# A change to a kernel

A Trainium2 kernel in raw Bass. Each change is traced through the code before it is run; then its result is given, and at the end why.

## The inputs

From the reference program:

~~~python
D_MODEL = 1024
BATCH = 1
SEQ = 512
DEPTH = 2
CHUNK = 64
SB_HEADS = 4
SB_HEAD_DIM = 64
SB_BLOCK = 128
GDN_HEADS = 4
GDN_HEAD_DIM = 128
GDN_CONV = 4
SC_WIDTH = 256
SC_CONV = 3
D_FF = 2816
PLE_DIM = 256
LN_EPS = 1e-5
NORM_EPS = 1e-6
ALPHA = (2 * DEPTH) ** 0.25
BETA = (8 * DEPTH) ** -0.25
SB_WIDTH = SB_HEADS * SB_HEAD_DIM
GDN_WIDTH = GDN_HEADS * GDN_HEAD_DIM
MIX_WIDTH = SB_WIDTH + GDN_WIDTH + SC_WIDTH
OFF_SB = 3 * SB_WIDTH
OFF_GDN_QKV = OFF_SB + 3 * GDN_WIDTH
OFF_GDN_Z = OFF_GDN_QKV + GDN_WIDTH
OFF_GDN_A = OFF_GDN_Z + GDN_HEADS
OFF_GDN_B = OFF_GDN_A + GDN_HEADS
IN_COLS = OFF_GDN_B + 3 * SC_WIDTH
HEAD_DIM = 128
N_MEM_TOK = 256
MEM_HEADS = 4
MEM_W = MEM_HEADS * HEAD_DIM
A_GROUPS = ((128, 1), (512, 4), (2048, 16))
N_A_GROUPS = len(A_GROUPS)
A_HEADS = 8
A_W = A_HEADS * HEAD_DIM
B_Q_HEADS = 8
B_KV_HEADS = 2
B_GROUP = B_Q_HEADS // B_KV_HEADS
B_W = B_Q_HEADS * HEAD_DIM
B_KV_W = B_KV_HEADS * HEAD_DIM
MIX_W = A_W
BRANCH_W = MIX_W + MEM_W
def setup_inputs(seed=0):
    out = dict(first_inputs(seed))
    for name, value in second_inputs(seed + 1).items():
        if name != "x":
            out[name + "_2"] = value
    return out
def setup_inputs(seed=0):
    import zlib
    import numpy as np
    out = dict(_drawn_inputs(seed))
    spreads = {}
    factors = {'gdn_norm_w': 8.0,
     'ple_b_gate': 8.0,
     'norm_g_2': 8.0,
     'mem_norm_g_2': 8.0,
     'mem_qn_g_2': 8.0,
     'mem_kn_g_2': 8.0,
     'qn_a_2': 8.0,
     'kn_a_2': 8.0,
     'qn_b_2': 8.0,
     'kn_b_2': 8.0}
    for name, (base, spread) in spreads.items():
        noise = np.random.default_rng([zlib.crc32(name.encode()), seed]).standard_normal(out[name].shape)
        drawn = base * np.exp(spread * noise) if base else spread * noise
        out[name] = __import__('jax').numpy.asarray(drawn.astype(out[name].dtype))
    for name, factor in factors.items():
        out[name] = (out[name] * factor).astype(out[name].dtype)
    return out
~~~

## The kernel

This version passes the check below. Parts that the changes do not touch are left out, as marked.

~~~python
from collections import namedtuple
from contextlib import ExitStack, contextmanager
import numpy as np
import concourse.bass as bass
from concourse import mybir
P = 128
S = 512
D = 1024
DC = D // P
DEPTH = 2
FF = 2816
FFC = FF // P
HEADS = 4
# ... lines 14 to 17 left out
NT = S // P
# ... lines 19 to 25 left out
SB_SCALE = 64 ** -0.5
# ... lines 27 to 50 left out
M_ONES, M_IDENT, M_UPPER, M_SUFFIX, M_DIAG, M_CAUSAL, M_LEVEL = range(7)
# ... lines 52 to 74 left out
    at, u = {}, 0
# ... lines 76 to 86 left out
def build(nc, T):
    g = Chip()
    with ExitStack() as ctx:
        at = [(nc.sbuf_base + 31) // 32 * 32]
        def place(name, shape, dt, where=None):
            size = int(np.prod(shape[1:])) * (2 if dt == BF16 else 4)
            off = at[0] if where is None else where
            t = nc.alloc_sbuf_tensor_at(name, list(shape), dt, offset=off)
            if where is None:
# ... lines 96 to 106 left out
        g.mat, _ = place("mat", (P, N_MAT, P), F32)
# ... lines 108 to 120 left out
        g.PR = over("proj_rest", (P, 16, S), F32, 24)
        g.AB = over("ab", (P, S), F32, 56)
        g.VT = over("sb_v_tok", (P, 4, 256), F32, 58)
        g.ZS = over("sb_z", (P, 2, 1280), F32, 62)
        g.SP = over("sb_softplus", (P, 2, 1280), F32, 72)
# ... lines 126 to 166 left out
        g.ps = ctx.enter_context(nc.psum_tensor("ps", [P, 8, S], F32))
        g.flat = g.ps[:, :, :].rearrange("p b n -> p (b n)")
        names = """out_done const_landed arena_landed ple_landed mem_landed mem_stored hi_ready lo_ready unit_done consts_done
# ... lines 170 to 172 left out
            sbvt_done sbv_copied z_mm zs_done ln_done sp_done sphi_done splo_done suf_done arg_done att_done sbo_done
# ... lines 174 to 184 left out
        block.sync(lambda sp: sync_program(nc, sp, g, T))
# ... lines 186 to 263 left out
def between(ops):
    out, held = [], []
    for op in ops:
        if isinstance(op, (Sum, Pair)):
            held.append(op)
        elif isinstance(op, Unit):
# ... lines 270 to 282 left out
    at = 1024 + S * (e % 3)
# ... lines 284 to 289 left out
    return R_A <= r < R_MEM[1] or r >= R_B
def rms_of(g, r, width):
    return g.RS[:, r % 2, 0:width] if width == N_MEM else g.ps[:, 2, :]
FAST = (R_MEM[0] + 7, R_A + 23, R_B + 1)
def parts(r):
    return r + 1 - sum(f <= r for f in FAST)
def square_cols(r, width):
    return slice(r % 2 * N_MEM, r % 2 * N_MEM + N_MEM) if width == N_MEM else slice(0, width)
def normed(g, r):
    if r in range(R_MEM[0], R_MEM[0] + 8) or r in range(R_MEM[1], R_MEM[1] + 8):
        t = r % 8
        return g.MK[:, t, :] if t < 4 else g.MQ[:, t - 4, :]
    if r < R_MEM[1]:
# ... lines 303 to 309 stand in the diff
def qk_tiles(v):
# ... lines 311 to 319 stand in the diff
SB_LEN = (512, 384, 256, 128)
def mixer_norm(l):
    return 4 * l + 1
def blocks(x, lev, side):
    return x.rearrange("p (q two b) -> p q two b", two=2, b=2 ** lev)[:, :, side, :]
def packed(x, lev):
    return x.rearrange("p (q b) -> p q b", b=2 ** lev)
SUMS = DC - 1
HALF = S // 2
HALVES = (slice(0, HALF), slice(HALF, S))
LAST = DC - 1
def late(n):
    return (6, 7) if n % 2 else (7,)
# ... lines 333 to 384 left out
def sync_program(nc, sp, g, T):
    s = g.s
    w = T["weights"]
    def load(k, u, wait):
        src = w[u, :, :]
        if wait is not None:
            sp.wait_ge(s.lo_ready, wait)
        sp.dma_start(g.raw[:, k, :], src).then_inc(g.raw_landed[k], 16)
    for u in range(RING):
        load(u, u, None)
        for j in range(4 * u, 4 * u + 4) if u < 2 else ():
            sp.dma_start(g.Y[:, j, :], T["x_t"][:, j, :]).then_inc(g.x_landed[j], 16)
    sp.dma_start(g.vec[:, :], T["vecs"]).then_inc(s.const_landed, 16)
    sp.dma_start(g.mat[:, :, :], T["mats"]).then_inc(s.const_landed, 16)
    sp.dma_start(g.MEM[:, :, :], T["mem_t"]).then_inc(s.mem_landed, 16)
    with sp.Fori(1, N_UNITS // RING) as i:
        for k in range(RING):
            src = w[bass.ds(sp.snap(i * RING + k), 1), :, :].rearrange("a p n -> p (a n)")
            sp.wait_ge(s.lo_ready, i * RING + (k - RING + 1))
            sp.dma_start(g.raw[:, k, :], src).then_inc(g.raw_landed[k], 16)
    for u in range(N_UNITS // RING * RING, N_UNITS):
        load(u % RING, u, u - RING + 1)
    for n, j in enumerate(OUT_BANKS):
        sp.wait_ge(s.y_done, Y_TAIL + 8 + n + 1)
        sp.dma_start(T["out"][:, j, :], g.Y[:, j, :]).then_inc(s.out_landed, 16)
    sp.wait_ge(s.out_landed, 16 * DC)
def pool_program(nc, pool, g, T):
# ... lines 412 to 430 left out
        cols = square_cols(r, width)
        pool.wait_ge(s.sqhi_done, parts(r))
        pool.tensor_tensor(g.SQ[:, 0, cols], g.T[:, 0, cols], g.SQ[:, 1, cols], ALU.subtract).then_inc(s.sqlo_done, 1)
    at = 0
# ... lines 435 to 443 left out
    for i in range(2):
# ... lines 445 to 448 left out
        for op in PLANS[i]:
            if isinstance(op, Unit) and op.r is not None and op.r not in FAST:
# ... lines 451 to 454 left out
def act_program(nc, act, g, T):
    s, ps, flat = g.s, g.ps, g.flat
    link = Link(act, s.act_link)
    fn = nc.scalar.activation
    eps_ffn, eps_ln, eps_rms, one = (g.small[:, 15, k:k + 1] for k in range(4))
# ... lines 460 to 481 left out
    def square(n, j, half=None):
        cols = slice(0, S) if half is None else HALVES[half]
        if j >= 2:
            act.wait_ge(s.sqsum_done, summed(n, j - 2))
        if half is None:
# ... lines 487 to 490 left out
    def inv_sqrt(out, src, scale, eps, sem):
        link(fn(out, src, ACT.Ln, scale=scale, bias=eps))
        fn(out, out, ACT.Exp, scale=-0.5).then_inc(sem, 1)
    def mean_square(n, half):
        act.wait_ge(s.stat_done, stat(n, half, 1))
        total, _ = norm_bank(g, n, half)
        fn(g.T[:, 0, HALVES[half]], total, ACT.Square, scale=1.0 / D).then_inc(s.mean_sq, 1)
    def deviation(n, half, eps):
# ... lines 499 to 501 left out
        link(fn(log, g.T[:, 6, HALVES[half]], ACT.Ln, bias=eps))
        act.wait_ge(s.centre_done, by_half(n, half, 1))
        fn(rstd, log, ACT.Exp, scale=-0.5).then_inc(s.std_done, 1)
    def x_rstd(i, part):
# ... lines 506 to 508 left out
        link(fn(log, total, ACT.Ln, scale=1.0 / D, bias=eps_rms))
        fn(rstd, log, ACT.Exp, scale=-0.5).then_inc(s.std_done, 1)
    def norm(n, eps, units, gates=None, middle=None):
        if n == 0:
            act.wait_ge(s.const_landed, 32)
            fn(g.ones[:, :], g.mat[:, M_ONES, :], ACT.Copy).then_inc(s.ones_done, 1)
            fn(g.suffix[:, :], g.mat[:, M_SUFFIX, :], ACT.Copy).then_inc(s.ones_done, 1)
# ... lines 516 to 519 left out
        def late_part(half):
            for j in late(n):
                if gates is not None:
# ... lines 523 to 531 left out
        for half in range(2):
            cols = HALVES[half]
            for j in range(DC):
                z, shift = norm_slot(g, n, j), vec("ln_b", 8 * n + j)
                act.wait_ge(s.norm_done, by_half(n, half, j))
                if n == 7:
                    if j >= 5:
                        act.wait_ge(s.rsum_done, rsum(0, half, j - 5))
                    fn(rms_square(g, 0, half, j), z, ACT.Square, bias=shift).then_inc(s.rsq_done, 1)
                else:
                    fn(g.XH[:, j, cols], z, ACT.Identity, bias=shift).then_inc(s.xhi_done, 1)
                fn(g.Y[:, j, cols], z, ACT.Identity, bias=shift).then_inc(s.x_done, 1)
# ... lines 544 to 548 left out
                if half == 0:
# ... lines 550 to 558 left out
                    if j == 7:
                        if n < 7:
                            next_unit()
                        if middle is not None:
                            middle()
        assert not units
    def x_square(j):
# ... lines 566 to 568 left out
        elif j >= 3:
# ... lines 570 to 623 left out
        norm(n, eps_ffn, [w0 + 12, w0 + 13, w0 + 14], None, arena if c % 2 else None)
    def mix_hi(m, k, chunk, src):
        fn(g.XH[:, chunk, :], src, ACT.Copy).then_inc(s.mixhi_done, 1)
    def mixer(m):
        u0 = BASE[f"mix{m}"]
        for v in range(29):
            if v == 28:
                act.preload_act_table(ACT.Silu)
                act.wait_ge(s.unit_done, u0 + 29)
            for t in qk_tiles(v):
                if t >= 3:
                    act.wait_ge(s.qkn_done, 8 * m + t - 2)
# ... lines 636 to 642 stand in the diff
            for t in qk_tiles(v):
                r = g.T[:, 4 + t % 3, :]
                act.wait_ge(s.ss_done, 8 * m + t + 1)
                inv_sqrt(r, ps[:, t % 3, :], 1.0, eps_rms, s.ssr_done)
            if v == V_DECAY - 1:
                act.wait_ge(s.gcol_done, m + 1)
                fn(g.small[:, 7, :], g.small[:, 5, :], ACT.Exp).then_inc(s.egc_done, 1)
            if V_DECAY <= v < V_DECAY + NT:
                n = v - V_DECAY
                act.wait_ge(s.gb_mm, 4 * m + n + 1)
                fn(g.EG[:, n, :], ps[:, 0, :], ACT.Exp).then_inc(s.eg_done, 1)
                act.wait_ge(s.dec_in, 4 * m + n + 1)
                link(fn(g.T[:, 4, :], g.T[:, 4, :], ACT.Exp))
                fn(g.T[:, 5, :], g.T[:, 5, :], ACT.Exp).then_inc(s.dec_out, 1)
            if v >= V_TURN:
                n = v - V_TURN
                for k in range(n, NT) if n == 2 else range(n, min(n, 1) + 1):
                    weights = g.small[:, 6, 4 * k:4 * k + 4]
                    act.wait_ge(s.kd_in, 4 * m + k + 1)
                    link(fn(weights, weights, ACT.Exp))
                act.wait_ge(s.kt_done, 4 * m + n + 1)
                for h in range(HEADS):
                    ins = fn(g.KD[:, n, h * P:(h + 1) * P], ps[:, 6, h * P:(h + 1) * P], ACT.Copy,
                             scale=g.small[:, 6, 4 * n + h:4 * n + h + 1])
                ins.then_inc(s.kd_done, 1)
            if v == V_VT:
                act.wait_ge(s.sbvt_done, m + 1)
                fn(g.VT[:, :, :].rearrange("p c d -> p (c d)"), flat[:, 6 * S:8 * S], ACT.Copy)\
                    .then_inc(s.sbv_copied, 1)
            if v == V_SBO:
                act.wait_ge(s.sbo_done, 4 * m + 4)
# ... lines 674 to 691 stand in the diff
            if v == V_GATES:
                act.wait_ge(s.gates_in, m + 1)
                link(fn(g.small[:, 2, :], g.small[:, 0, :], ACT.Abs))
                link(fn(g.small[:, 2, :], g.small[:, 2, :], ACT.Exp, scale=-1.0))
                link(fn(g.small[:, 2, :], g.small[:, 2, :], ACT.Ln, bias=one))
                link(fn(g.small[:, 4, :], g.small[:, 1, :], ACT.Exp, scale=-1.0))
                fn(g.small[:, 8, 0:4], vec("a_log", 4 * m, 4), ACT.Exp).then_inc(s.gates_out, 1)
            if v in (16, 19):
                act.preload_act_table(ACT.Silu)
                for t in range(0, 8) if v == 16 else range(8, 12):
                    act.wait_ge(s.proj_evac, 29 * m + V_CONV + t + 1)
                    fn(g.CV[:, t, :], g.CV[:, t, :], ACT.Silu).then_inc(s.cvs_done, 1)
# ... lines 704 to 711 left out
        for e in range(m * (STEPS - NT), (m + 1) * (STEPS - NT)):
# ... lines 713 to 724 left out
            if j in (11, 13):
                k = (j - 11) // 2
                act.wait_ge(s.proj_evac, 29 * m + V_SC + 5 + k)
                mix_hi(m, 2 + k, 6 + k, g.PR[:, 12 + k, :])
            if j in (15, 18, 21, 24):
                k = j // 3 - 5
                act.wait_ge(s.proj_evac, 29 * m + V_Z + k + 1)
                fn(g.PR[:, k, :], g.PR[:, k, :], ACT.Silu).then_inc(s.z_done, 1)
# ... lines 733 to 756 left out
    def ple(l):
# ... lines 758 to 763 left out
        for j in range(early(n)):
# ... lines 765 to 772 left out
            fn(g.T[:, 4 + j % 2, :], ps[:, j % 4, :], ACT.Sigmoid, bias=vec("ple_b", 8 * l + j))\
# ... lines 774 to 778 left out
        def gate(j, half):
# ... lines 780 to 785 left out
            link(fn(out, ps[:, LATE_BANK[3][j, half], 0:HALF], ACT.Exp, scale=-1.0,
                    bias=g.small[:, 12, 8 * l + j:8 * l + j + 1]))
            link(fn(out, out, ACT.Ln, bias=one))
            fn(out, out, ACT.Exp, scale=-1.0).then_inc(s.sig_done, 1)
# ... lines 790 to 797 left out
        cols = square_cols(r, width)
# ... lines 799 to 807 left out
    def qk_rstd(r, width=S):
# ... lines 809 to 812 left out
        link(fn(log, ps[:, 2, square_cols(r, width)], ACT.Ln, scale=1.0 / P, bias=eps_rms))
        fn(rms_of(g, r, width), log, ACT.Exp, scale=-0.5).then_inc(s.qrs_done, 1)
    flat_t = g.T[:, :, :].rearrange("p a b -> p (a b)")
    def group_b(op):
        e0, n, k = op
        if 2 <= k <= n + 1:
# ... lines 819 to 822 left out
            fn(flat_t[:, 2560:2560 + width], flat[:, 6 * S:6 * S + width], ACT.Copy).then_inc(s.ptc_done, 1)
        if k < n:
# ... lines 825 to 827 left out
            fn(prob_b(flat_t, e), ps[:, 4 + e % 2, 0:ATT_WIDTH[att_kind(e)[0]]], ACT.Exp,
               bias=g.small[:, 9, e % 2:e % 2 + 1], accum_out=g.small[:, 10, e % 2:e % 2 + 1]).then_inc(s.p_done, 1)
    def group(op):
# ... lines 831 to 834 left out
        if 1 <= k <= n:
# ... lines 836 to 840 left out
            fn(flat_t[:, 2560:2560 + width], flat[:, 6 * S:6 * S + width], ACT.Copy).then_inc(s.ptc_done, 1)
        if k < n:
# ... lines 843 to 850 left out
            fn(buf, src, ACT.Exp, scale=-1.0 if kind == "a" else 1.0, bias=g.small[:, 9, e % 2:e % 2 + 1],
# ... lines 852 to 923 left out
    def ahead(h):
        if h < AHEAD:
# ... lines 926 to 929 left out
            link(fn(out, g.G[:, h, :], ACT.Exp, scale=-1.0))
            link(fn(out, out, ACT.Ln, bias=one))
            fn(out, out, ACT.Exp, scale=-1.0).then_inc(s.osig_done, 1)
        if 2 <= h < AHEAD + 2:
            gated_hi(1, h - 2)
    def attend(i):
        def item(op):
            if isinstance(op, Group):
                group(op)
            elif isinstance(op, Pair):
# ... lines 940 to 943 left out
        after = None
        for op in PLANS[i]:
            if not isinstance(op, Unit):
                item(op)
                if after is not None:
                    ahead(after)
                after = None
            else:
# ... lines 952 to 954 left out
                if op.r is not None:
# ... lines 956 to 1003 left out
def dve_program(nc, dve, g, T):
    s, ps, flat = g.s, g.ps, g.flat
    link = Link(dve, s.dve_link)
    v = nc.vector
    ones, ident, upper = g.mat[:, M_ONES, :], g.mat[:, M_IDENT, :], g.mat[:, M_UPPER, :]
# ... lines 1009 to 1012 left out
    def over_heads(x):
        return x.unsqueeze(1).broadcast_to([P, 4, P])
    def over_cols(k, n):
        return g.small[:, k, 4 * n:4 * n + 4].unsqueeze(2).broadcast_to([P, 4, P])
    def small4(k):
        return g.small[:, k, :].rearrange("p (n h) -> p n h", h=4)
    def add_up(acc, sq, j, sem, count):
        if j == 0:
            v.tensor_copy(acc, sq).then_inc(sem, 1)
        else:
            v.tensor_tensor(acc, acc, sq, ALU.add).then_inc(sem, 1)
        dve.wait_ge(sem, count)
    def sum_y(n, j, half=None):
        cols = slice(0, S) if half is None else HALVES[half]
        if half is None:
# ... lines 1028 to 1031 left out
    def sum_sq(n, j, half=None):
        cols = slice(0, S) if half is None else HALVES[half]
# ... lines 1034 to 1038 left out
    def norm(n, write, middle=None):
# ... lines 1040 to 1048 left out
        def variance(half):
# ... lines 1050 to 1052 left out
            link(v.scalar_tensor_tensor(out=var, in0=squares, scalar=1.0 / D, in1=g.T[:, 0, HALVES[half]],
# ... lines 1054 to 1057 left out
        def centre(half, j):
            if j < DC:
                total, _ = norm_bank(g, n, half)
                y = g.Y[:, j, HALVES[half]]
                v.scalar_tensor_tensor(out=y, in0=total, scalar=-1.0 / D, in1=y, op0=ALU.mult, op1=ALU.add)\
# ... lines 1063 to 1072 left out
        def low(half, j):
            if n < 7:
# ... lines 1075 to 1077 left out
                v.scalar_tensor_tensor(out=g.XL[:, j, cols], in0=norm_slot(g, n, j), scalar=vec("ln_b", 8 * n + j),
                                       in1=g.XH[:, j, cols], op0=ALU.add, op1=ALU.subtract).then_inc(s.xlo_done, 1)
        late_part(0)
        variance(0)
        for half in range(2):
            dve.wait_ge(s.std_done, 2 * n + half + 1)
            for j in range(DC):
# ... lines 1085 to 1092 left out
                if half and j == 3 and middle is not None:
                    middle()
            low(half, DC - 1)
    def ffn(c, n):
# ... lines 1097 to 1135 left out
        def write(j, half=None):
            cols = slice(0, S) if half is None else HALVES[half]
            src, ready = (ps[:, j, :], s.y_done) if half is None else \
                (ps[:, LATE_BANK[0][j, half], 0:HALF], s.ylate_done)
            v.scalar_tensor_tensor(out=g.Y[:, j, cols], in0=g.Y[:, j, cols], scalar=2 * ALPHA, in1=src,
                                   op0=ALU.mult, op1=ALU.add).then_inc(ready, 1)
# ... lines 1142 to 1160 left out
    def mixer(m):
        u0 = BASE[f"mix{m}"]
        def convolve(t, src):
            def tap(d):
                return vec("conv", 48 * m + 12 * (3 - d) + t)
            link(v.tensor_scalar(g.CV[:, t, :], src, tap(0), None, ALU.mult))
            for d in (1, 2, 3):
                ins = v.scalar_tensor_tensor(out=g.CV[:, t, d:S], in0=src[:, 0:S - d], scalar=tap(d),
                                             in1=g.CV[:, t, d:S], op0=ALU.mult, op1=ALU.add)
                if d < 3:
                    link(ins)
            ins.then_inc(s.proj_evac, 1)
        def short_conv(k, src):
            t, c = k // 2 % 2, g.PR[:, 10 + 3 * (k // 2 % 2), :]
            h = g.PR[:, 12 + 2 * t, :]
# ... lines 1176 to 1183 left out
            link(v.tensor_scalar(h, c, tap(0), None, ALU.mult))
            for d in (1, 2):
                link(v.scalar_tensor_tensor(out=h[:, d:S], in0=c[:, 0:S - d], scalar=tap(d), in1=h[:, d:S],
                                            op0=ALU.mult, op1=ALU.add))
        def gate_short(t, src):
            v.tensor_tensor(g.PR[:, 12 + t, :], g.PR[:, 12 + 2 * t, :], src, ALU.mult).then_inc(s.proj_evac, 1)
        def decays(n):
# ... lines 1191 to 1196 left out
            link(v.tensor_tensor(heads(diff), heads(diff), over_cols(5, n), ALU.subtract))
            v.tensor_tensor(heads(t4), heads(diff), over_heads(g.mat[:, M_CAUSAL, :]), ALU.min)
# ... lines 1199 to 1201 left out
            link(v.tensor_tensor(g.M[:, n, :], ps[:, 1, :], t5, ALU.mult))
            link(v.tensor_tensor(heads(g.M[:, n, :]), heads(g.M[:, n, :]), over_cols(4, n), ALU.mult))
            v.tensor_tensor(g.QKM[:, n, :], ps[:, 2, :], t4, ALU.mult).then_inc(s.m_done, 1)
            dve.wait_ge(s.m_done, e + 1)
        def coupling(j):
            lev = j // NT
            mask, src, out = g.mat[:, M_LEVEL + lev, :], g.M[:, j % NT, :], g.C[:, j % 2, :]
            if j >= 2:
                dve.wait_ge(s.xmat_done, m * STEPS + j - 1)
            if lev:
                b = 2 ** lev
                mask = blocks(mask, lev, 0).unsqueeze(1).broadcast_to([P, 4, 64 // b, b])
# ... lines 1214 to 1224 left out
        def step(j):
# ... lines 1226 to 1233 left out
                    .then_inc(s.e_done, 1)
            else:
                bank, lev = 4 + 2 * (k % 2), j // NT
                part = blocks(g.E[:, k, :], lev, 1)
                dve.wait_ge(s.e_done, m * STEPS + j - NT + 1)
                dve.wait_ge(s.ymat_done, m * (STEPS - NT) + j - NT + 1)
                v.tensor_tensor(part, part, packed(ps[:, bank, 0:2 * P], lev), ALU.subtract).then_inc(s.e_done, 1)
            if j in (8, 10):
                mix_low(m, j // 2 - 4, j // 2 - 4, sb_out(g, j // 2 - 4))
            if j in (12, 14):
                mix_low(m, j // 2 - 4, j // 2, g.PR[:, 6 + j // 2, :])
        for w in range(29):
# ... lines 1246 to 1252 stand in the diff
                    .then_inc(s.splo_done, 1)
            dve.wait_ge(s.unit_done, u0 + w + 1)
            src = ps[:, mix_bank(w), :]
            if w == 0:
                v.tensor_copy(g.AB[0:8, :], src[0:8, :]).then_inc(s.proj_evac, 1)
            elif V_CONV <= w < V_SC:
                convolve(w - V_CONV, src)
            elif V_SC <= w < V_SC + 4:
                short_conv(w - V_SC, src)
            elif V_SC + 4 <= w < V_Z:
                gate_short(w - V_SC - 4, src)
            else:
                k = w - V_SB + 4 if w < V_CONV else w - V_Z
                v.tensor_copy(g.PR[:, k, :], src).then_inc(s.proj_evac, 1)
            if w == SB_START:
                dve.wait_ge(s.ab_t, m + 1)
                ab = ps[:, 7, 0:32].rearrange("p (n c) -> p n c", c=8)
# ... lines 1270 to 1294 stand in the diff
                    .then_inc(s.arg_done, 1)
            if w == V_GATES + 1:
                dve.wait_ge(s.gates_out, m + 1)
                ga, sp, gg, beta = (g.small[:, k, :] for k in (0, 2, 3, 4))
                link(v.scalar_tensor_tensor(out=sp, in0=ga, scalar=0.0, in1=sp, op0=ALU.max, op1=ALU.add))
                link(v.tensor_tensor(small4(2), small4(2),
                                     g.small[:, 8, 0:4].unsqueeze(1).broadcast_to([P, 4, 4]), ALU.mult))
                v.tensor_scalar(gg, sp, -1.0, None, ALU.mult).then_inc(s.g_done, 1)
                link(v.tensor_scalar(beta, beta, 1.0, None, ALU.add))
                link(v.reciprocal(beta, beta))
                dve.wait_ge(s.g_done, m + 1)
                for n in range(NT):
                    v.tensor_tensor(heads(g.T[:, n, :]), over_heads(upper), over_cols(3, n), ALU.mult)\
# ... lines 1308 to 1312 left out
            if w == V_DECAY - 1:
# ... lines 1314 to 1318 left out
                link(v.tensor_tensor(g.small[:, 7, :], g.small[:, 7, :], g.small[:, 4, :], ALU.mult))
# ... lines 1320 to 1338 left out
        def gated(n):
# ... lines 1340 to 1342 left out
            v.scalar_tensor_tensor(out=g.CV[:, 0:4, cols], in0=heads(ps[:, 2, :]), scalar=vec("gnorm", m),
                                   in1=g.PR[:, 0:4, cols], op0=ALU.mult, op1=ALU.mult).then_inc(s.ogate_done, 1)
# ... lines 1345 to 1355 left out
        for n in range(NT):
            e = 4 * m + n
            cols = slice(n * P, (n + 1) * P)
            if n:
                dve.wait_ge(s.ks_done, 3 * m + n)
                link(v.tensor_tensor(heads(g.TM[:, :]), heads(ps[:, 0, :]), over_cols(7, n), ALU.mult))
# ... lines 1362 to 1370 left out
            elif n < NT - 1:
                decay = heads(g.EG[:, n, :])[:, :, P - 1:P].broadcast_to([P, 4, P])
                dve.wait_ge(s.s_done, 3 * m + n)
                link(v.tensor_tensor(heads(g.SD[:, :]), heads(g.ST[:, n % 2, :]), decay, ALU.mult))
                dve.wait_ge(s.o_mm, e)
                dve.wait_ge(s.ds_mm, 3 * m + n + 1)
                v.tensor_tensor(g.ST[:, (n + 1) % 2, :], g.SD[:, :], ps[:, 3, :], ALU.add).then_inc(s.s_done, 1)
# ... lines 1378 to 1384 left out
        def write(j, half=None):
            cols = slice(0, S) if half is None else HALVES[half]
            src, ready = (ps[:, OUT_BANK[j % 4], :], s.y_done) if half is None else \
                (ps[:, LATE_BANK[1][j, half], 0:HALF], s.ylate_done)
            v.scalar_tensor_tensor(out=g.Y[:, j, cols], in0=g.Y[:, j, cols], scalar=ALPHA, in1=src,
                                   op0=ALU.mult, op1=ALU.add).then_inc(ready, 1)
# ... lines 1391 to 1403 left out
    def ple(l):
# ... lines 1405 to 1408 left out
        def write(j, half=None):
            cols = slice(0, S) if half is None else HALVES[half]
            proj = ps[:, 4 + j % 4, cols] if half is None else g.PP[:, j - 6, cols]
            link(v.tensor_tensor(g.T[:, 6, cols], g.T[:, 4 + j % 2, cols], proj, ALU.mult))
            v.scalar_tensor_tensor(out=g.Y[:, j, cols], in0=g.Y[:, j, cols], scalar=ALPHA, in1=g.T[:, 6, cols],
                                   op0=ALU.mult, op1=ALU.add).then_inc(s.y_done if half is None else s.ylate_done, 1)
# ... lines 1415 to 1440 left out
    def memory_norm(i):
        dve.wait_ge(s.mem_std, 1)
        def rest(j):
# ... lines 1444 to 1446 left out
        for j in range(DC):
# ... lines 1448 to 1451 left out
            if j >= 1:
                rest(j - 1)
        rest(DC - 1)
    def qk_raw(r, u, out, bank, width=S, at=0):
# ... lines 1456 to 1464 left out
    def qk_rope(r, u):
# ... lines 1466 to 1482 left out
        if r < R_MEM[1]:
            link(v.stream_shuffle(partner, g.TR[0:32, :], [(i + 16) % 32 for i in range(32)]))
        v.tensor_tensor(x[0:n, :], x[0:n, :], partner, ALU.add).then_inc(s.qraw_done, 1)
# ... lines 1486 to 1501 left out
    def group_b(op):
        e0, n, k = op
        if 1 <= k <= n:
# ... lines 1505 to 1507 left out
            link(v.reciprocal(den, den))
# ... lines 1509 to 1518 left out
    def group(op):
# ... lines 1520 to 1524 left out
        if k < n:
# ... lines 1526 to 1530 left out
            if kind == "a":
                dve.wait_ge(s.pt_mm, e - 1)
                v.tensor_tensor_reduce(buf, flat[:, 4 * S:4 * S + width], g.MASK[:, c, :], -1.0, -2 * MASKED, ALU.add,
# ... lines 1534 to 1540 left out
        if k < n:
            dve.wait_ge(s.p_done, e + 1)
            link(v.reciprocal(den, den))
# ... lines 1544 to 1549 left out
        cols = X_PARTS[i][part]
# ... lines 1551 to 1594 left out
    def ahead(h):
        if h < AHEAD:
# ... lines 1597 to 1599 left out
            link(v.tensor_tensor(o, o, g.G[:, h, :], ALU.mult))
# ... lines 1601 to 1615 left out
    def attend(i):
        dve.wait_ge(s.arena_landed, 16 * ARENA_LANDED[i])
        def item(op):
            if isinstance(op, Group):
                group(op)
            elif isinstance(op, Pair):
# ... lines 1622 to 1625 left out
        after = None
        for op in PLANS[i]:
            if not isinstance(op, Unit):
                item(op)
                if after is not None:
                    ahead(after)
                after = None
            else:
# ... lines 1634 to 1647 left out
                elif op.r is not None and roped(op.r):
                    qk_rope(op.r, op.u)
                elif op.r is not None and (i or op.kind != "mem_k"):
# ... lines 1651 to 1657 left out
    def tail(i):
# ... lines 1659 to 1664 left out
        for half in range(2):
# ... lines 1666 to 1670 left out
            for n in range(4):
# ... lines 1672 to 1676 left out
                v.tensor_tensor(g.Y[:, j, :], g.Y[:, j, :], ps[:, j, :], ALU.add).then_inc(s.y_done, 1)
# ... lines 1678 to 1699 left out
def pe_program(nc, pe, g, T):
    s, ps, flat = g.s, g.ps, g.flat
    mm = nc.tensor.matmul
    ones, ident = g.mat[:, M_ONES, :], g.mat[:, M_IDENT, :]
    def weight(u):
        return g.wh[:, u % RING, :], g.wl[:, u % RING, :]
    def tile(u0, i, out, xh, xl, mid=(), joins=None, suffix=None):
        wh, wl = weight(u0)
        pe.wait_ge(s.lo_ready, i * RING + (u0 + 1))
        for kc in range(DC):
# ... lines 1710 to 1712 left out
            if kc == DC // 2 and suffix is not None:
                suffix_sums(suffix)
            if kc == DC // 2 and joins is not None:
# ... lines 1716 to 1764 left out
        per = chunks // 2
# ... lines 1766 to 1798 left out
        cols = HALVES[half]
# ... lines 1800 to 1832 left out
    def stats(n, half):
        cols = HALVES[half]
# ... lines 1835 to 1840 left out
        mm(squares, ones, g.T[:, 1, cols], start=False, stop=False, skip_group_check=True)
# ... lines 1842 to 1844 left out
        mm(squares, ones, g.T[:, 2 + LAST % 2, cols], start=False, stop=True, skip_group_check=True)\
# ... lines 1846 to 1885 left out
    def suffix_sums(e):
        pe.wait_ge(s.ones_done, 2)
        pe.wait_ge(s.splo_done, e + 1)
        for c in range(NT):
            for c2 in range(c, NT):
                at, cols = SB_OFF[c] + (c2 - c) * P, slice(SB_OFF[c2], SB_OFF[c2] + SB_LEN[c2])
                out, sums = flat[:, at:at + SB_LEN[c2]], g.suffix[:, :] if c2 == c else g.ones[:, :]
                mm(out, sums, g.SPH[:, cols], start=c2 == c, stop=False, skip_group_check=True)
                ins = mm(out, sums, g.SPL[:, e % 2, cols], start=False, stop=c2 == NT - 1, skip_group_check=True)
        ins.then_inc(s.suf_done, 1)
    def join_x(m, j):
# ... lines 1897 to 1902 left out
                ins = mm(ps[:, k, c], g.C[:, j % 2, c], blocks(g.E[:, k, 2 * pair * P:2 * (pair + 1) * P], lev, 1),
                         start=True, stop=True)
        else:
            for h in range(HEADS):
                c = slice(h * P, (h + 1) * P)
                ins = nc.tensor.transpose(ps[:, k, c], g.C[:, j % 2, c], ident)
        ins.then_inc(s.xmat_done, 1)
    def mixer(m):
        u0 = BASE[f"mix{m}"]
        first_tiles(mixer_norm(m), u0, [ps[:, b, :] for b in range(3)])
        for v in range(3, 29):
            bank = mix_bank(v)
# ... lines 1915 to 1921 stand in the diff
                pe.wait_ge(s.proj_evac, 29 * m + SB_START)
                for n in range(NT):
                    ins = nc.tensor.transpose(ps[:, 7, 8 * n:8 * n + 8], g.AB[0:8, n * P:(n + 1) * P],
                                              ident[0:8, 0:8])
                ins.then_inc(s.ab_t, 1)
            if v == V_VT:
                pe.wait_ge(s.proj_evac, 29 * m + V_CONV)
                pe.wait_ge(s.gates_in, m + 1)
                for c in range(NT):
                    for t in range(2):
# ... lines 1932 to 1955 stand in the diff
                else:
                    pe.wait_ge(s.arg_done, 4 * m + 4)
                pe.wait_ge(s.qksq_done, 8 * m + t + 1)
                mm(ps[:, t % 3, :], ones, g.T[:, 4 + t % 3, :], start=True, stop=True).then_inc(s.ss_done, 1)
            if v == V_DECAY - 1:
                pe.wait_ge(s.g_done, m + 1)
                pe.wait_ge(s.ssr_done, 8 * m + 6)
                mm(ps[:, 2, 0:16], g.mat[:, M_UPPER, :], g.small[:, 3, :], start=True, stop=True)\
                    .then_inc(s.gcol_mm, 1)
            if V_DECAY <= v < V_DECAY + NT:
                n = v - V_DECAY
                cols = slice(n * P, (n + 1) * P)
                if n == 0:
# ... lines 1969 to 1975 left out
                for h in range(HEADS):
                    mm(ps[:, 1, h * P:(h + 1) * P], g.CV[:, 4 + h, cols], g.CV[:, 4 + h, cols],
                       start=True, stop=True)
                for h in range(HEADS):
# ... lines 1980 to 1982 left out
            if v >= V_TURN:
# ... lines 1984 to 1990 left out
                for h in range(HEADS):
# ... lines 1992 to 1995 left out
                for h in range(HEADS):
# ... lines 1997 to 2044 left out
        for n in range(NT):
            e, cols = 4 * m + n, slice(n * P, (n + 1) * P)
            if n:
                state = g.ST[:, n % 2, :]
                pe.wait_ge(s.s_done, 3 * m + n)
                for h in range(HEADS):
# ... lines 2051 to 2056 left out
            for h in range(HEADS):
# ... lines 2058 to 2065 left out
            if n < NT - 1:
                for h in range(HEADS):
# ... lines 2068 to 2073 left out
            for h in range(HEADS):
# ... lines 2075 to 2128 left out
    def value_unit(u, v, kks, width, hi, lo, cols, banks, mid=(), freed=None, after=None):
        wh, wl = weight(u)
        pe.wait_ge(s.lo_ready, u + 1)
        order = range(len(cols)) if after is None else (0, 1, 3, 2)
        end = (v + 1) * kks == DC and len(cols) == NT
        for i, t in enumerate(order):
# ... lines 2135 to 2137 left out
            if after is not None:
                pe.wait_ge(*((s.qraw_done, after), (s.qsq_done, after + 1), (s.qk_done, after + 1),
                             (s.qraw_done, after + 1))[banks[t]])
            if v == 0 and freed is not None:
# ... lines 2142 to 2173 left out
    def group_b(op):
        e0, n, k = op
        if 2 <= k <= n + 1:
# ... lines 2177 to 2180 left out
            for b in range(ATT_WIDTH[att_kind(e)[0]] // P):
                ins = nc.tensor.transpose(flat[:, 6 * S + b * P:6 * S + (b + 1) * P], p[:, b * P:(b + 1) * P], ident)
            ins.then_inc(s.pt_mm, 1)
        if k >= 3:
# ... lines 2185 to 2189 left out
            for b, blk in enumerate(blocks):
                ins = mm(ps[:, 7, 0:P], blk, flat_t[:, 2560 + b * P:2560 + (b + 1) * P], start=b == 0,
                         stop=b == len(blocks) - 1)
            ins.then_inc(s.o_mm2, 1)
        if k < n:
# ... lines 2195 to 2197 left out
            for q, key, at, width in scores(e):
                ins = mm(flat[:, 4 * S + at:4 * S + at + width], q, key, start=True, stop=True)
            ins.then_inc(s.s_mm, 1)
    def group(op):
# ... lines 2202 to 2205 left out
        if 1 <= k <= n:
# ... lines 2207 to 2213 left out
            for b in range(ATT_WIDTH[att_kind(e)[0]] // P):
                ins = nc.tensor.transpose(flat[:, 6 * S + b * P:6 * S + (b + 1) * P],
                                          flat_t[:, at + b * P:at + (b + 1) * P], ident)
            ins.then_inc(s.pt_mm, 1)
        if k >= 2:
# ... lines 2219 to 2229 left out
            for b, blk in enumerate(blocks):
                ins = mm(out, blk, flat_t[:, 2560 + b * P:2560 + (b + 1) * P], start=b == 0,
                         stop=b == len(blocks) - 1)
            ins.then_inc(s.o_mm2, 1)
        if k < n:
# ... lines 2235 to 2241 left out
            elif e >= 2:
                pe.wait_ge(s.p_done, e - 1)
            for q, key, at, width in scores(e):
                ins = mm(flat[:, 4 * S + at:4 * S + at + width], q, key, start=True, stop=True)
# ... lines 2246 to 2276 left out
    def item(op):
        if isinstance(op, Group):
            group(op)
        elif isinstance(op, Pair):
# ... lines 2281 to 2299 left out
    def attend(i):
        for op in PLANS[i]:
# ... lines 2302 to 2307 left out
            elif op.kind == "a_v":
# ... lines 2309 to 2312 left out
            elif op.kind == "b_v":
                value_unit(op.u, op.t, 4, 256, g.XH, g.XL, natural, range(4), op.mid, None,
                           R_B + 1 if op.t == 0 else None)
            elif op.kind == "gate":
# ... lines 2317 to 2320 left out
            else:
# ... lines 2322 to 2324 left out
                if op.kind == "a_qk":
                    half, t = divmod(op.r - R_A, 24)
# ... lines 2327 to 2434 left out
def vector_table(x):
    rows = lambda a: np.broadcast_to(a.reshape(1, -1), (P, a.size))
    sep = {"ln_g": columns(x["ln_g"]), "ln_b": columns(x["ln_b"]), "conv": columns(x["gdn_conv_w"]),
           "sconv": columns(x["sc_conv_w"]), "gnorm": columns(x["gdn_norm_w"]), "a_log": rows(x["gdn_a_log"]),
           "dt_bias": rows(x["gdn_dt_bias"]), "ple_b": columns(x["ple_b_gate"]), "norm_g": columns(x["norm_g_2"]),
# ... lines 2440 to 2443 left out
def matrices():
# ... lines 2445 to 2451 left out
    out[:, M_DIAG] = np.where(i <= j, NEG, 0.0)
# ... lines 2453 to 2509 left out
~~~

## The check

Each version is built for the chip and then run in the instruction-level simulator with its race detector on. The run must end, and the outputs must be finite and agree with the reference within bounds. A version can fail by a data race, a semaphore race, a deadlock, NaN or inf, wrong values, a read of memory that it has not written, or a refusal by the build. The simulator fills memory that was never written with NaN and refuses most reads of bytes that still belong to an earlier tile. The race detector takes semaphore waits and drains, with what follows from them, as order. Queue order serves between TensorE's matmuls and transposes, except in the row-tile case below; on another engine it does not order a compute instruction's write after an earlier compute instruction's read, whatever the distance. It also counts as data races, when nothing orders them, two engines on one PSUM bank and 32-partition quadrant, reads included; two matmuls from different row tiles of one tiling mode into one bank and quadrant; and two Pool instructions in which different Q7 cores both read or both write the same 16 partitions, the cores being counted from each operand's start partition. A wait on an engine's compute instruction covers its earlier compute instructions. Most reads of SBUF or PSUM bytes last written under another tensor's name are refused, padding included.

## Change 1, to the kernel above

~~~diff
--- before.py
+++ after.py
@@ -303,7 +303,7 @@
         return g.QR[:, (r - R_A) // 6 % 2, (r - R_A) % 6, :]
     return g.BK[:, r - R_B, :] if r < R_B + 2 else g.BQ[:, r - R_B - 2, :]
 V_SB, V_CONV, V_SC, V_Z = 1, 7, 19, 25
-SB_START, SB_STEP = 5, 4
+SB_START, SB_STEP = 5, 8
 V_VT, V_GATES, V_SBO = 7, 8, 24
 V_QKN, V_DECAY, V_TURN = 20, 23, 25
 OUT_BANK = (5, 6, 7, 3)
@@ -311,9 +311,17 @@
     return range(3 * (v - V_QKN), min(3 * (v - V_QKN) + 3, 8)) if V_QKN <= v < V_DECAY else ()
 def mix_bank(v):
     return v % 4 if v < SB_START else 3 + (v - SB_START) % 3
-def sb_head(v, lag):
-    h, rest = divmod(v - SB_START - lag, SB_STEP)
-    return h if rest == 0 and 0 <= h < HEADS else None
+def sb_pair(v, lag):
+    p, rest = divmod(v - SB_START - lag, SB_STEP)
+    return p if rest == 0 and 0 <= p < HEADS // 2 else None
+def sb_head(v, lags):
+    for k in range(2):
+        p = sb_pair(v, lags[k])
+        if p is not None:
+            return 2 * p + k
+    return None
+SB_HI, SB_LO, SB_ARG, SB_SUM = (2, 4), (3, 5), (3, 5), (4, 6)
+SB_PHASE = (slice(0, 512), slice(512, 1280))
 def sb_out(g, t):
     return g.T[:, (6, 0)[t], :]
 SB_OFF = (0, 512, 1024, 896)
@@ -636,7 +644,7 @@
                 fn(g.T[:, 4 + t % 3, :], g.CV[:, t, :], ACT.Square).then_inc(s.qksq_done, 1)
             if v < 28:
                 hi(u0 + v + 4)
-            h = sb_head(v, 3)
+            h = sb_head(v, SB_SUM)
             if h is not None:
                 act.wait_ge(s.arg_done, 4 * m + h + 1)
                 fn(g.ZS[:, h % 2, :], g.ZS[:, h % 2, :], ACT.Exp).then_inc(s.att_done, 1)
@@ -674,18 +682,19 @@
                 act.wait_ge(s.gb_mm, 4 * m + 1)
                 for k in range(2):
                     fn(sb_out(g, k), ps[:, 6 + k, :], ACT.Copy).then_inc(s.so_done, 1)
-            h = sb_head(v, 0)
+            for ph in range(2):
+                p = sb_pair(v, ph)
+                if p is not None:
+                    sp = g.SP[:, :, SB_PHASE[ph]]
+                    act.wait_ge(s.zs_done, 4 * m + 2 * p + ph + 1)
+                    if p:
+                        act.wait_ge(s.suf_done, 4 * m + 2 * p)
+                    link(fn(sp, g.ZS[:, :, SB_PHASE[ph]], ACT.Abs))
+                    link(fn(sp, sp, ACT.Exp, scale=-1.0))
+                    fn(sp, sp, ACT.Ln, bias=one).then_inc(s.ln_done, 1)
+            h = sb_head(v, SB_HI)
             if h is not None:
-                sp = g.SP[:, h % 2, :]
-                act.wait_ge(s.zs_done, 4 * m + h + 1)
-                if h >= 2:
-                    act.wait_ge(s.suf_done, 4 * m + h - 1)
-                link(fn(sp, g.ZS[:, h % 2, :], ACT.Abs))
-                link(fn(sp, sp, ACT.Exp, scale=-1.0))
-                fn(sp, sp, ACT.Ln, bias=one).then_inc(s.ln_done, 1)
-            h = sb_head(v, 1)
-            if h is not None:
-                act.wait_ge(s.sp_done, 4 * m + h + 1)
+                act.wait_ge(s.sp_done, 4 * m + 2 * (h // 2) + 2)
                 if h:
                     act.wait_ge(s.suf_done, 4 * m + h)
                 fn(g.SPH[:, :], g.SP[:, h % 2, :], ACT.Copy).then_inc(s.sphi_done, 1)
@@ -1246,7 +1255,7 @@
             if w == 28:
                 for j in range(2):
                     step(j)
-            h = sb_head(w, 2)
+            h = sb_head(w, SB_LO)
             if h is not None:
                 dve.wait_ge(s.sphi_done, 4 * m + h + 1)
                 v.tensor_tensor(g.SPL[:, h % 2, :], g.SP[:, h % 2, :], g.SPH[:, :], ALU.subtract)\
@@ -1270,25 +1279,29 @@
                 v.tensor_tensor(small4(0), ab[:, :, 0:4],
                                 vec("dt_bias", 4 * m, 4).unsqueeze(1).broadcast_to([P, 4, 4]), ALU.add)
                 v.tensor_copy(small4(1), ab[:, :, 4:8]).then_inc(s.gates_in, 1)
-            h = sb_head(w, 0)
-            if h is not None:
-                zs = g.ZS[:, h % 2, :]
-                dve.wait_ge(s.z_mm, 4 * m + h + 1)
-                if h >= 2:
-                    dve.wait_ge(s.sbo_done, 4 * m + h - 1)
-                link(v.tensor_scalar(zs, flat[:, 0:1280], SB_SCALE, None, ALU.mult))
-                for c in range(NT):
-                    blk = zs[:, SB_OFF[c]:SB_OFF[c] + P]
-                    ins = v.tensor_tensor(blk, blk, g.mat[:, M_DIAG, :], ALU.add)
-                ins.then_inc(s.zs_done, 1)
-            h = sb_head(w, 1)
-            if h is not None:
-                sp = g.SP[:, h % 2, :]
-                dve.wait_ge(s.zs_done, 4 * m + h + 1)
-                dve.wait_ge(s.ln_done, 4 * m + h + 1)
-                v.scalar_tensor_tensor(out=sp, in0=g.ZS[:, h % 2, :], scalar=0.0, in1=sp, op0=ALU.max, op1=ALU.add)\
-                    .then_inc(s.sp_done, 1)
-            h = sb_head(w, 2)
+            for ph in range(2):
+                p = sb_pair(w, ph)
+                if p is not None:
+                    dve.wait_ge(s.z_mm, 4 * m + 2 * p + ph + 1)
+                    if p:
+                        dve.wait_ge(s.sbo_done, 4 * m + 2 * p)
+                    for at, cols in ((0, slice(0, 512)),) if ph == 0 else \
+                            ((0, slice(512, 1024)), (2 * S, slice(1024, 1280))):
+                        link(v.tensor_scalar(g.ZS[:, :, cols], flat[:, at:at + 2 * (cols.stop - cols.start)]
+                                             .rearrange("p (h n) -> p h n", h=2), SB_SCALE, None, ALU.mult))
+                    for c in (0,) if ph == 0 else (1, 2, 3):
+                        blk = g.ZS[:, :, SB_OFF[c]:SB_OFF[c] + P]
+                        ins = v.tensor_tensor(blk, blk, g.mat[:, M_DIAG, :].unsqueeze(1).broadcast_to([P, 2, P]), ALU.add)
+                    ins.then_inc(s.zs_done, 1)
+            for ph in range(2):
+                p = sb_pair(w, 1 + ph)
+                if p is not None:
+                    sp = g.SP[:, :, SB_PHASE[ph]]
+                    dve.wait_ge(s.zs_done, 4 * m + 2 * p + ph + 1)
+                    dve.wait_ge(s.ln_done, 4 * m + 2 * p + ph + 1)
+                    v.scalar_tensor_tensor(out=sp, in0=g.ZS[:, :, SB_PHASE[ph]], scalar=0.0, in1=sp, op0=ALU.max,
+                                           op1=ALU.add).then_inc(s.sp_done, 1)
+            h = sb_head(w, SB_ARG)
             if h is not None:
                 dve.wait_ge(s.suf_done, 4 * m + h + 1)
                 v.tensor_tensor(g.ZS[:, h % 2, :], g.ZS[:, h % 2, :], flat[:, 0:1280], ALU.subtract)\
@@ -1915,7 +1928,7 @@
             last = [w for w in range(v) if mix_bank(w) == bank]
             if last:
                 pe.wait_ge(s.proj_evac, 29 * m + last[-1] + 1)
-            h = sb_head(v, 3)
+            h = sb_head(v, SB_SUM)
             tile(u0 + v, 0, ps[:, bank, :], g.XH, g.XL, joins=m if v == 28 else None,
                  suffix=None if h is None else 4 * m + h)
             if v == SB_START:
@@ -1932,24 +1945,30 @@
                         at = 6 * S + c * 256 + t * P
                         ins = nc.tensor.transpose(flat[:, at:at + P], g.PR[:, 8 + t, c * P:(c + 1) * P], ident)
                 ins.then_inc(s.sbvt_done, 1)
-            h = sb_head(v, 0)
-            if h is not None:
-                rows, t = slice(64 * (h % 2), 64 * (h % 2) + 64), h // 2
-                if h:
-                    pe.wait_ge(s.arg_done, 4 * m + h)
-                for c in range(NT):
-                    ins = mm(flat[:, SB_OFF[c]:SB_OFF[c] + SB_LEN[c]], g.PR[rows, 6 + t, c * P:(c + 1) * P],
-                             g.PR[rows, 4 + t, c * P:S], start=True, stop=True)
-                ins.then_inc(s.z_mm, 1)
-            h = sb_head(v, 4)
-            if h is not None:
-                pe.wait_ge(s.att_done, 4 * m + h + 1)
+            for ph in range(2):
+                p = sb_pair(v, ph)
+                if p is not None:
+                    if ph:
+                        pe.wait_ge(s.zs_done, 4 * m + 2 * p + 1)
+                    elif p:
+                        pe.wait_ge(s.arg_done, 4 * m + 2 * p)
+                    for c, at in ((0, 0),) if ph == 0 else ((1, 0), (3, 384), (2, 2 * S)):
+                        for h in range(2):
+                            rows, to = slice(64 * h, 64 * h + 64), at + h * (256 if c == 2 else S)
+                            ins = mm(flat[:, to:to + SB_LEN[c]], g.PR[rows, 6 + p, c * P:(c + 1) * P],
+                                     g.PR[rows, 4 + p, c * P:S], start=True, stop=True)
+                    ins.then_inc(s.z_mm, 1)
+            p = sb_pair(v, 7)
+            if p is not None:
+                pe.wait_ge(s.att_done, 4 * m + 2 * p + 2)
                 pe.wait_ge(s.sbv_copied, m + 1)
                 for c in range(NT):
-                    ins = mm(ps[64 * (h % 2):64 * (h % 2) + 64, 6 + h // 2, c * P:S], g.VT[:, c, 64 * h:64 * h + 64],
-                             g.ZS[:, h % 2, SB_OFF[c]:SB_OFF[c] + SB_LEN[c]], start=c == 0, stop=c == NT - 1,
-                             skip_group_check=True)
-                ins.then_inc(s.sbo_done, 1)
+                    for h in range(2):
+                        at = 64 * (2 * p + h)
+                        ins = mm(ps[64 * h:64 * h + 64, 6 + p, c * P:S], g.VT[:, c, at:at + 64],
+                                 g.ZS[:, h, SB_OFF[c]:SB_OFF[c] + SB_LEN[c]], start=c == 0, stop=c == NT - 1,
+                                 skip_group_check=True)
+                ins.then_inc(s.sbo_done, 2)
             for t in qk_tiles(v):
                 if t >= 3:
                     pe.wait_ge(s.ssr_done, 8 * m + t - 2)
~~~

### Trace

1. The hunks, in order.
- Constants: `SB_STEP` goes from 4 to 8. `sb_pair`, a two-lag `sb_head`, the lag pairs `SB_HI, SB_LO, SB_ARG, SB_SUM` and `SB_PHASE` are new.
- ACT, attention Exp: moves to lag `SB_SUM`, on `ZS`, `arg_done`, `att_done`.
- ACT softplus: now per pair and phase over `ZS`/`SP` column halves, on `zs_done`, `suf_done`, `ln_done`. The SPH copy waits `sp_done` at 2*(h//2)+2.
- DVE, SPL: lag `SB_LO`.
- DVE, scores: z evacuation per phase from `flat`, diagonal add, softplus sum per phase, and ARG at `SB_ARG`.
- PE: suffix lag; z matmuls per pair and phase into banks 0 to 2; `sbo` per pair into bank 6+p, with `sbo_done` raised by 2.

2. Schedule by hand. With `SB_START` 5, pair 0 has phase 0 at v=5 and phase 1 at v=6; pair 1 has them at 13 and 14. HI falls at 7, 9, 15, 17; LO and ARG at 8, 10, 16, 18; SUM at 9, 11, 17, 19; the value product at 12 and 20. No two heads share a v for one lag pair, since the lags in a pair differ by 2 and the period is 8. `V_SBO` at 24 follows 20. Heads go in the order 0, 1, 2, 3 in each list, so the counters keep their meaning.

3. Is there a cycle of waits? PE v=6 waits `zs_done` 1, which DVE raises at w=5 after `z_mm` 1 from PE v=5. DVE w=6 takes `z_mm` 2, then phase 0's `ln_done` 1, from ACT v=5. DVE w=7 takes `ln_done` 2 from ACT v=6. ACT v=7 waits `sp_done` 2, given at DVE w=7. DVE w=8 takes `sphi_done` 1, raises `splo_done` 1, then after unit 8 waits `suf_done` 1, which PE gives inside tile 9. Tile 9 uses bank 3+4%3=4, last used by w=6, already evacuated. ACT v=9 takes `arg_done` 1 and then `suf_done` 1 for SPH. PE v=12 takes `att_done` 2 from ACT v=11. DVE w=13 takes `z_mm` 3 (PE v=13, after `arg_done` 2 from w=10) and `sbo_done` 2. The last trip, v=16 to 20, repeats this 8 later. The printed waits form no cycle.

4. Are the z columns laid out consistently? Phase 0 puts c=0 at flat 0 to 512 (head 0) and 512 to 1024 (head 1); DVE reads `flat[:, 0:1024]` as [P,2,512] into `ZS[:, :, 0:512]`. Phase 1 puts c=1 at 0 and 512 (384 wide), c=3 at 384 and 896 (128 wide), matching `SB_OFF` 512 and 896 in ZS columns 512 to 1024. c=2 goes to 1024 to 1280 and 1280 to 1536; DVE reads 1024 to 1536 as [P,2,256] into ZS columns 1024 to 1280. Lengths 384+128 and 256 fill the phase, so the values match. Each matmul stays inside one 512-column bank.

5. Do several `start=True` in one bank lose data? c=1 and c=3 share bank 0 for head 0. The Trainium skill's PSUM page says `first_mm` clears bits and not data, and nothing here accumulates on the earlier result. The numbers stand.

6. Which part of the array issues each z matmul? `rows = slice(64 * h, 64 * h + 64)` selects `g.PR[rows, 6 + p, ...]` and `g.PR[rows, 4 + p, ...]`, so K is 64: head 0 starts at partition 0, head 1 at partition 64. The TensorE page says the row position comes from where the SBUF operands start, and that tiles in different row groups run concurrently. These are two row tiles of one 64-row mode, and each output spans all 128 partitions.

7. Do the two row tiles ever meet in a bank? In phase 0, `to` is 0 (bank 0) and 512 (bank 1). In phase 1, c=1 gives 0 and 512, and c=3 gives 384 and 896: again head 0 in bank 0, head 1 in bank 1. For c=2, `to = at + h * (256 if c == 2 else S)` with `at = 2 * S`: head 0 at 1024, head 1 at 1280. Both are in bank 2 (columns 1024 to 1535), in all four quadrants. The inner loop issues them back to back with no wait between; the only increment, `ins.then_inc(s.z_mm, 1)`, follows the second.

8. Can something close this? Disjoint columns do not: the PSUM page says two TensorE writes from different row tiles of one mode into one bank and quadrant collide, and that software must synchronise them. Queue order is excluded across row tiles by the check. Before the change, head 0 and head 1 went at v=5 and v=9, with `pe.wait_ge(s.arg_done, 4 * m + h)` before the second; that wait now stands only before a new pair. The new `zs_done` wait separates phase 0 from phase 1, not the two c=2 matmuls. The conflict occurs on every pair, v=6 first.

9. Reuse of `ZS` and `SP`. Pair 1 overwrites `ZS` on DVE after `sbo_done` 2, whose matmuls followed both Exps. ACT overwrites `SP` after `suf_done` 2, which follows `splo_done` 2, itself after `sphi_done` 2; so the ACT copy and DVE reads of `SP` are done. ARG at w=8 overwrites `ZS` after `sphi_done` 1, which follows `sp_done` 2, so the softplus reads are closed as well.

10. Reuse of banks 0 to 2. The suffix sums for head 0 wait `splo_done` 1, raised after DVE's phase 1 evacuation. Those for head 1 wait `splo_done` 2, raised after ARG 0. Pair 1's phase 0 waits `arg_done` 2. At v=5 the first z comes after `proj_evac` 5, so w=4's bank 0 is free and PR 4 and 6 (w=1, 3) exist.

11. The value product writes `ps[64 * h:64 * h + 64, 6 + p, ...]` with K 128: column tiles in distinct quadrants of one bank, so `start` for one head does not clear the other's bits. `then_inc(s.sbo_done, 2)` brings the total to 2, then 4, which meets waits of `4 * m + 2 * p` and `4 * m + 4`. The skill speaks of compute increments of 1; whether the builder refuses 2 is not shown, so it carries little weight. The DVE reads take one PSUM operand each, which is legal.

12. Weighing. The layout, counters and buffer reuse hold. The c=2 pair in phase 1 puts row tiles 0 and 64 into bank 2 with nothing between, on every schedule and from v=6 of the first mixer. The forecast is a reported PSUM data race between these two matmuls; the small remaining doubts are the increment of 2 and unseen builder behaviour.

Verdict before the run: it fails with a data race (chance of passing: 8 in 100).

### Result

The version failed with a data race.

~~~text
PsumBankConflict: PSUM bank conflict (core 0): PE WRITE(ps) and the earlier PE WRITE(ps) both use PSUM bank 2, partitions 0-31, and nothing orders them: the earlier instruction is PE instruction #1911 and engine PE is only synchronized with PE instructions through #1882. PSUM collision: two Tensor Engine matmuls from different row tiles (stationary operands at SBUF partitions 0 and 64, tiling mode 64x128) write the same PSUM bank quadrant (partitions 0-127 and 0-127) without ordering. The PE array runs different row tiles of one tiling mode concurrently; on trn2 this is NRT error 1004 (PSUM_COLLISION) at 4 or more fp32 columns per matmul and silently wrong sums at 1-2 columns.
Prior Instruction I-11819 :  PE Matmult out=[dt.float32@ps_set+1024:[[4096, 128], [1, 256]]] in=[dt.float32@proj_rest_65_set+2304:[[8192, 64], [1, 256]], dt.float32@proj_rest_65_set+3328:[[8192, 64], [1, 128]]] start_tensor_calc=True stop_tensor_calc=True tile_size=(64, 128) tile_position=(0, 0) 
Current Instruction I-11820 :  PE Matmult out=[dt.float32@ps_set+1280:[[4096, 128], [1, 256]]] in=[dt.float32@proj_rest_65_set+526592:[[8192, 64], [1, 256]], dt.float32@proj_rest_65_set+527616:[[8192, 64], [1, 128]]] start_tensor_calc=True stop_tensor_calc=True tile_size=(64, 128) tile_position=(64, 0)  update:S[z_mm]++1
~~~

## Trying a fix

Step 7 found this fault. The message's outputs at `ps` columns 1024 and 1280 are head 0's and head 1's `c == 2` matmuls, 256 wide in bank 2, from tile positions (0, 0) and (64, 0). Nothing orders I-11819 before I-11820, so a completion wait must.

~~~diff
--- before.py
+++ after.py
@@ -1283,5 +1283,5 @@
                 p = sb_pair(w, ph)
                 if p is not None:
-                    dve.wait_ge(s.z_mm, 4 * m + 2 * p + ph + 1)
+                    dve.wait_ge(s.z_mm, 6 * m + 3 * p + 2 * ph + 1)
                     if p:
                         dve.wait_ge(s.sbo_done, 4 * m + 2 * p)
@@ -1956,4 +1956,7 @@
                         for h in range(2):
                             rows, to = slice(64 * h, 64 * h + 64), at + h * (256 if c == 2 else S)
+                            if c == 2 and h:
+                                ins.then_inc(s.z_mm, 1)
+                                pe.wait_ge(s.z_mm, 6 * m + 3 * p + 2)
                             ins = mm(flat[:, to:to + SB_LEN[c]], g.PR[rows, 6 + p, c * P:(c + 1) * P],
                                      g.PR[rows, 4 + p, c * P:S], start=True, stop=True)
~~~

Head 0's `c == 2` matmul now raises `z_mm`, and PE waits for it before head 1's. Each pair raises `z_mm` three times; DVE waits for 1 and 3 of them, plus 6 per mixer. The second increment follows PE's `zs_done` wait, hence DVE's first wait, so no count races. The risks are a left-out user of `z_mm` and a fault that the collision hid; the traced counters and buffer reuse make both unlikely. Chance of passing: 86 in 100.

The patched version passed the check.

The run confirms that ordering the two matmuls removes the conflict and that the new `z_mm` counts fit their waits; the patched version was not run on a chip. The patch cures the fault and keeps the pairing and phases. It gives up the overlap of the two `c == 2` matmuls, and holds later PE work until head 0's is complete. A separate bank for head 1's block, with DVE's read changed to match, would also part them, but the printed lines show none that is simply free: `mix_bank` takes banks 3 to 5 from `SB_START` on, and banks 6 and 7 hold transposes and value products, so that remedy would need its own waits.

## Why change 1 failed

The deciding rule stands in the PSUM page of the Trainium skill and in the check: different row tiles of one mode may not write one bank and quadrant unordered, and queue order does not serve there. In the first kernel every head also used that bank for this block, but `pe.wait_ge(s.arg_done, 4 * m + h)` separated the heads. A chip is harmed: the page gives error 1004 at 4 or more fp32 columns.

The trace in hindsight. Steps 6 to 8 decided it. The doubt of step 11 about `then_inc(s.sbo_done, 2)` is settled for the build and simulator, since the patched version keeps that line and passes; that pass also bears out the waits of step 3 and the reuse of steps 9 and 10, with one `z_mm` wait added. No second fault showed.

To carry over. When a change batches matmuls whose operands start at different partition offsets, work out the PSUM bank of each output for each row tile. Two row tiles of one mode need different banks (or quadrants) or a wait or an explicit drain between them, and disjoint columns are not enough.
